# A change to a kernel

A Trainium2 kernel in Tile. Each change is traced through the code before it is run; then its result is given, and at the end why.

## The inputs

From the reference program:

~~~python
D_MODEL = 1024
BATCH = 1
SEQ = 256
DEPTH = 2
MIX_WIDTH = D_MODEL
POOL_WIDTH = MIX_WIDTH // 2
POOL_WINDOWS = (2, 4, 8, 16)
POOL_GROUPS = len(POOL_WINDOWS)
POOL_GC = POOL_WIDTH // POOL_GROUPS
N_HEADS = 4
QK_NOPE = 128
QK_ROPE = 64
V_HEAD = 128
QK_HEAD = QK_NOPE + QK_ROPE
MLA_WIDTH = N_HEADS * V_HEAD
Q_LORA = 384
KV_LORA = 256
ROPE_THETA = 10000.0
SOFTMAX_SCALE = 1.0 / math.sqrt(QK_HEAD)
Q_BLOCK = 128
IN_COLS = POOL_WIDTH + Q_LORA + KV_LORA + QK_ROPE
D_FF = 2816
N_SUBLAYERS = 3
EPS = 1e-6
DEPTH_2 = 1
D_MIX = D_MODEL
D_SSM = D_MIX // 2
D_ATTN = D_MIX - D_SSM
SSM_GROUP = 16
N_SSM_GROUPS = D_SSM // SSM_GROUP
SSM_STATE = 64
DT_MIN = 1e-3
DT_MAX = 1e-1
HEAD_DIM = 64
N_HEADS_2 = D_ATTN // HEAD_DIM
MOBA_BLOCK = 256
MOBA_TOPK = 3
Q_CHUNK = 16
D_FF_2 = -(-8 * D_MODEL // (3 * 256)) * 256
RMS_EPS = 1e-6
_first_inputs = second_inputs
_narrow_inputs = second_inputs
_drawn_inputs = setup_inputs
def setup_inputs(seed=0):
    out = dict(first_inputs(seed))
    for name, value in second_inputs(seed + 1).items():
        if name != "x":
            out[name + "_2"] = value
    return out
def setup_inputs(seed=0):
    import zlib
    import numpy as np
    out = dict(_drawn_inputs(seed))
    spreads = {}
    factors = {'q_a_norm': 3.371, 'ssm_a_re_2': 2.887}
    for name, (base, spread) in spreads.items():
        noise = np.random.default_rng([zlib.crc32(name.encode()), seed]).standard_normal(out[name].shape)
        drawn = base * np.exp(spread * noise) if base else spread * noise
        out[name] = __import__('jax').numpy.asarray(drawn.astype(out[name].dtype))
    for name, factor in factors.items():
        out[name] = (out[name] * factor).astype(out[name].dtype)
    return out
~~~

## The kernel

This version passes the check below. Parts that the changes do not touch are left out, as marked.

~~~python
import math
from contextlib import ExitStack
import numpy as np
import concourse.bass as bass
import concourse.tile as tile
from concourse import mybir
from concourse._compat import with_exitstack
F32 = mybir.dt.float32
F32R = mybir.dt.float32r
I32 = mybir.dt.int32
AF = mybir.ActivationFunctionType
ALU = mybir.AluOpType
AX = mybir.AxisListType
PSUM = bass.MemoryType.PSUM
P = 128
D = 1024
S = 256
F = 2816
NF = F // P
ND = D // P
EPS = 1e-6
NEG = -1.0e30
WCH = 2048
ROWS = {}
_n = 0
for _name, _r in (
    ("c", 8), ("ffn1_norm", 16), ("mix_norm", 16), ("ffn2_norm", 16), ("pool_scale", 8),
    ("q_a_norm", 6), ("kv_a_norm", 4), ("final_norm", 8), ("g_pre_mix_2", 8), ("b_glu_2", 4),
    ("g_ssm_out_2", 4), ("g_attn_out_2", 4), ("g_post_mix_2", 8), ("g_pre_ffn_2", 8),
    ("ssm_d_2", 4), ("ssm_a_re_2", 16), ("ssm_a_im_2", 16), ("ssm_log_dt_2", 16), ("ada_b", 144),
):
    ROWS[_name] = (_n, _r)
    _n += _r
NROWS = -(-_n // P) * P
ADA_PARTS = [(0, 1), (0, 0), (0, 2), (0, 4), (0, 3), (0, 5), (0, 7), (0, 6), (0, 8), (1, 1), (1, 0), (1, 2),
             (1, 4), (1, 3), (1, 5), (1, 7), (1, 6), (1, 8)]
C_ID, C_PERM, C_MASK, C_SEL, C_INV, C_SGN, C_CNT = 0, 128, 256, 640, 644, 645, 646
NCONST = C_CNT + 4 * 16
@with_exitstack
def kernel_body(ctx: ExitStack, tc: tile.TileContext, a: dict, out: bass.AP):
    nc = tc.nc
    dve, act, pool, pe, sp = nc.vector, nc.scalar, nc.gpsimd, nc.tensor, nc.sync
    keep = ctx.enter_context(tc.tile_pool(name="keep", bufs=1))
    wraw = ctx.enter_context(tc.tile_pool(name="wraw", bufs=4))
    whi = ctx.enter_context(tc.tile_pool(name="whi", bufs=3))
    wlo = ctx.enter_context(tc.tile_pool(name="wlo", bufs=2))
    tmp = ctx.enter_context(tc.tile_pool(name="tmp", bufs=2))
    sml = ctx.enter_context(tc.tile_pool(name="sml", bufs=2))
    cur = {}
    early = ExitStack()
    cur["pm"] = early.enter_context(tc.tile_pool(name="pm", bufs=2, space=PSUM))
    cur["ps"] = early.enter_context(tc.tile_pool(name="ps", bufs=4, space=PSUM))
    wada = early.enter_context(tc.tile_pool(name="wada", bufs=1))
    def kt(shape, name, dt=F32):
        return keep.tile(shape, dt, name=name, tag=name)
    def big():
        return cur["pm"].tile([P, 2, 512], F32, name="pmt", tag="pmt")
    def bank(tag="pst", bufs=None):
        return cur["ps"].tile([P, 512], F32, name=tag, tag=tag, bufs=bufs)
    def two():
        return cur["ps"].tile([P, 2, S], F32, name="two", tag="two", bufs=3)
    def mm(o, l, r, st, sp_, shared=False):
        pe.matmul(o, l, r, start=st, stop=sp_, skip_group_check=shared)
    def mm3(o, wh, wl, xh, xl, st, sp_, shared=False):
        mm(o, wh, xh, st, False, shared)
        mm(o, wh, xl, False, False, shared)
        mm(o, wl, xh, False, sp_, shared)
    cst = kt([P, NCONST], "cst")
    sp.dma_start(cst, a["cst"])
    setup = ExitStack()
    first = setup.enter_context(tc.tile_pool(name="first", bufs=1))
    rows = first.tile([P, NROWS // P, P], F32, name="rows", tag="rows")
    sp.dma_start(rows, a["rows"].rearrange("(b p) c -> p b c", p=P))
    posi = first.tile([P, S], I32, name="posi", tag="posi", bufs=1)
    sp.dma_start(posi, a["positions"].to_broadcast([P, S]))
    ident = cst[:, C_ID:C_ID + P]
    perm = cst[:, C_PERM:C_PERM + P]
    mask = cst[:, C_MASK:C_MASK + 384]
    sel4 = cst[:, C_SEL:C_SEL + 4]
    ones = kt([P, P], "ones")
    pool.memset(ones, 1.0)
    cols = kt([P, NROWS], "cols")
    for b in range(NROWS // P):
        t = bank()
        pe.transpose(t[:, :P], rows[:, b, :], ident)
        act.copy(cols[:, b * P:(b + 1) * P], t[:, :P])
    def col(name, i=0, n=None):
        r0, r = ROWS[name]
        n = r if n is None else n
        return cols[:, r0 + i:r0 + i + n]
    c_act = kt([P, 8], "c_act")
    act.activation(c_act, col("c"), AF.Silu)
    mods = [kt([P, 9, 8], f"mod{l}") for l in range(2)]
    stream = []
    def add_w(src, key):
        stream.append((key, src))
    def add_ada(i):
        for k in range(8):
            stream.append(("ada", i, k))
    ada_state = {}
    def ada_step(e):
        _, g, k = e
        raw = wraw.tile([P, WCH], F32, name="raw", tag="raw")
        sp.dma_start(raw, a["ada_w"][g, k])
        if k == 0:
            ada_state["acc"] = wada.tile([P, WCH], F32, name="adacc", tag="adacc", bufs=1)
            dve.tensor_scalar(out=ada_state["acc"], in0=raw, scalar1=c_act[:, 0:1], scalar2=None, op0=ALU.mult)
            return
        acc = ada_state["acc"]
        dve.scalar_tensor_tensor(out=acc, in0=raw, scalar=c_act[:, k:k + 1], in1=acc,
                                 op0=ALU.mult, op1=ALU.add)
        if k < 7:
            return
        pt = bank()
        for s in range(4):
            mm(pt[32 * s:32 * s + 32, :], ones[:, :32], acc[:, s * 512:(s + 1) * 512], True, True)
        row = wada.tile([P, 512], F32, name="adrow", tag="adrow", bufs=1)
        act.copy(row, pt)
        pc = bank()
        for i in range(4):
            mm(pc[:, 4 * i:4 * i + 4], row[:, i * P:(i + 1) * P], sel4, True, True)
        for gi in range(2):
            l, p = ADA_PARTS[2 * g + gi]
# ... lines 124 to 131 left out
    def pump_one():
        e = stream[state["i"]]
        state["i"] += 1
        if e[0] == "ada":
            ada_step(e)
            return
        key, src = e
        n = 1
        for d_ in src.shape[1:]:
            n *= d_
        raw = wraw.tile([P, WCH], F32, name="raw", tag="raw")
        sp.dma_start(raw[:, :n], src)
        h = whi.tile([P, WCH], F32R, name="whi", tag="whi")
        act.copy(h[:, :n], raw[:, :n])
        lo = wlo.tile([P, WCH], F32R, name="wlo", tag="wlo")
        dve.tensor_tensor(out=lo[:, :n], in0=raw[:, :n], in1=h[:, :n].bitcast(F32), op=ALU.subtract)
        ready[key] = (h, lo)
    AHEAD = 2
    def pump_to(key):
        idx = next(j for j in range(len(stream)) if stream[j][0] == key)
        seen = 0
        tgt = idx + 1
        while tgt < len(stream) and seen < AHEAD:
            if stream[tgt][0] != "ada":
                seen += 1
            tgt += 1
        while state["i"] < tgt:
            pump_one()
    def modulation(l, p):
        last = ("ada", ADA_PARTS.index((l, p)) // 2, 7)
        while last in stream[state["i"]:]:
            pump_one()
        return mods[l][:, p, :]
    def weight(key):
        pump_to(key)
        h, lo = ready.pop(key)
        return h, lo
    def mix(wl, al):
        na, nw = len(al), len(wl)
        j = 0
        for i, w in enumerate(wl):
            while j < na and (j * nw) <= i * na:
                stream.append(al[j])
                j += 1
            stream.append(w)
        stream.extend(al[j:])
    def collect(fn, *args):
        k = len(stream)
        fn(*args)
        r = stream[k:]
        del stream[k:]
        return r
    def ffn_gu(tag, w):
        return [((tag, "gu", f), w[f].rearrange("p g k c -> p (g k c)")) for f in range(NF)]
    def ffn_dn(tag, w):
        return [((tag, "dn", d, h), w[d, :, 11 * h:11 * h + 11].rearrange("p f c -> p (f c)"))
                for d in range(ND) for h in range(2)]
    def mix1(l):
        r = [(("m", l, "z", i), a["w_in"][l, i].rearrange("p m k c -> p (m k c)")) for i in range(3)]
        r.append((("m", l, "kv"), a["w_kv_b"][l]))
        r += [(("m", l, "z", i), a["w_in"][l, i].rearrange("p m k c -> p (m k c)")) for i in (3, 4)]
        r += [(("m", l, "q", i), a["w_q_b"][l, i].rearrange("p m k c -> p (m k c)")) for i in range(2)]
        r += [(("m", l, "o", g, i), a["w_out"][l, g, i].rearrange("p m k c -> p (m k c)"))
              for g in range(2) for i in range(2)]
        return r
# ... lines 197 to 226 left out
    pool.memset(ml[:, :, 256:258].bitcast(F32), 0.0)
    def split(hi, lo, src, scale=None, eng=None):
        if scale is None:
            act.copy(hi, src)
            (eng or dve).tensor_tensor(out=lo, in0=src, in1=hi.bitcast(F32), op=ALU.subtract)
        else:
            act.activation(hi, src, AF.Copy, scale=scale)
            dve.scalar_tensor_tensor(out=lo, in0=src, scalar=scale, in1=hi.bitcast(F32),
                                     op0=ALU.mult, op1=ALU.subtract)
    def scaled_gain(name, i, l, part):
        g = sml.tile([P, 8], F32, name="gsc", tag="gsc", bufs=3)
        dve.scalar_tensor_tensor(out=g, in0=modulation(l, part), scalar=1.0, in1=col(name, i, 8),
                                 op0=ALU.add, op1=ALU.mult)
        return g
    def gate_col(l, part, f):
        g = sml.tile([P, 8], F32, name="gate", tag="gate", bufs=3)
        dve.tensor_scalar(out=g, in0=modulation(l, part), scalar1=f, scalar2=None, op0=ALU.mult)
        return g
    def shift_in(l, part):
        m = modulation(l, part).unsqueeze(2)
        act.copy(mh[:, :, 256:257], m)
        dve.tensor_tensor(out=ml[:, :, 256:257], in0=m,
                          in1=mh[:, :, 256:257].bitcast(F32), op=ALU.subtract)
    class SumSq:
        def __init__(self, tag="ssq"):
            self.t = tmp.tile([P, S], F32, name=tag, tag=tag, bufs=2 if tag == "ssq" else 1)
            self.first = True
        def add(self, src, scale=1.0, bias=0.0):
            if self.first:
                act.activation(self.t, src, AF.Square, scale=scale, bias=bias)
                self.first = False
            else:
                q = tmp.tile([P, S], F32, name="sq", tag="sq", bufs=2)
                act.activation(q, src, AF.Square, scale=scale, bias=bias)
                pool.tensor_tensor(out=self.t, in0=self.t, in1=q, op=ALU.add)
        def mean(self, n):
            pt = bank()
            for b in range(2):
                mm(pt[:, b:b + 1], self.t[:, b * P:(b + 1) * P], ones[:, 0:1], True, True)
            v = sml.tile([P, 2], F32, name="msq", tag="msq", bufs=4)
            dve.tensor_scalar(out=v, in0=pt[:, 0:2], scalar1=1.0 / n, scalar2=None, op0=ALU.mult)
            return v
    def rsqrt(v, n=2):
        e = sml.tile([P, n], F32, name="rs_e", tag="rs_e", bufs=4)
        dve.tensor_scalar(out=e, in0=v, scalar1=EPS, scalar2=None, op0=ALU.add)
        u = sml.tile([P, n], F32, name="rs_u", tag="rs_u", bufs=4)
        y = sml.tile([P, n], F32, name="rs_y", tag="rs_y", bufs=6)
        dve.tensor_scalar(out=u.bitcast(I32), in0=e.bitcast(I32), scalar1=1, scalar2=None,
                          op0=ALU.logical_shift_right)
        dve.tensor_scalar(out=y.bitcast(I32), in0=u.bitcast(I32), scalar1=-1.0, scalar2=float(0x5F3759DF),
                          op0=ALU.mult, op1=ALU.add)
        for _ in range(3):
            dve.tensor_tensor(out=u, in0=y, in1=y, op=ALU.mult)
            dve.scalar_tensor_tensor(out=u, in0=u, scalar=-0.5, in1=e, op0=ALU.mult, op1=ALU.mult)
            dve.scalar_tensor_tensor(out=y, in0=u, scalar=1.5, in1=y, op0=ALU.add, op1=ALU.mult)
        return y
    def spread(y):
        dg = tmp.tile([P, S], F32, name="diag", tag="diag", bufs=2)
        for b in range(2):
            dve.tensor_scalar(out=dg[:, b * P:(b + 1) * P], in0=ident, scalar1=y[:, b:b + 1],
                              scalar2=None, op0=ALU.mult)
        pt = bank()
        mm(pt[:, :S], ones, dg, True, True)
        r = tmp.tile([P, S], F32, name="rrep", tag="rrep", bufs=4)
        act.copy(r, pt[:, :S])
        return r
    def over_tokens(r):
        return r.unsqueeze(1).to_broadcast([P, 2, S])
    def ffn_up(tag, r, shifted, gh, gl):
        N = 258 if shifted else 256
        for f in range(NF):
# ... lines 298 to 305 left out
            t = cur["p"].tile([P, 2, S], F32, name="t_gu", tag="t_gu", bufs=2)
            dve.tensor_tensor(out=t, in0=pt[:, :, :S], in1=over_tokens(r), op=ALU.mult)
            sg = tmp.tile([P, S], F32, name="t_s", tag="t_s", bufs=2)
            gg = cur["p"].tile([P, S], F32, name="t_g", tag="t_g", bufs=2)
            if shifted:
                bc = sml.tile([P, 2], F32, name="bc", tag="bc", bufs=3)
# ... lines 312 to 319 left out
    def ffn_down(tag, gh, gl, after):
        for d in range(ND):
            pt = big()
            for h in range(2):
                wh, wl = weight((tag, "dn", d, h))
                for j in range(11):
                    f = 11 * h + j
                    mm3(pt[:, 0, :S], wh[:, j * P:(j + 1) * P], wl[:, j * P:(j + 1) * P],
                        gh[:, f], gl[:, f], f == 0, f == NF - 1)
            after(d, pt[:, 0, :S])
    def residual(gate, gsc, ssq):
        def after(d, pt):
            dve.scalar_tensor_tensor(out=x[:, d], in0=pt, scalar=gate[:, d:d + 1], in1=x[:, d],
                                     op0=ALU.mult, op1=ALU.add)
            ssq.add(x[:, d])
            split(mh[:, d, :S], ml[:, d, :S], x[:, d], gsc[:, d:d + 1])
        return after
    TWO_PI = 2.0 * math.pi
# ... lines 338 to 340 left out
    MAGIC = 1.5 * 2.0 ** 23
    HALF = float(np.float32(math.pi / 2))
    PIF = 3.1415925
    def sincos(ang, sin_out, cos_out, shape, pool_):
# ... lines 345 to 356 left out
        dve.tensor_scalar(out=k, in0=k, scalar1=-1.0, scalar2=HALF, op0=ALU.mult, op1=ALU.add)
        act.activation(cos_out, k, AF.Sin)
    def exp_(dst, src, n, pool_):
        LN2H = 0.693359375
        LN2L = math.log(2.0) - LN2H
        xx, k, r, p_ = pool_([P, n]), pool_([P, n]), pool_([P, n]), pool_([P, n])
        dve.tensor_scalar(out=xx, in0=src, scalar1=-87.0, scalar2=88.0, op0=ALU.max, op1=ALU.min)
        dve.tensor_scalar(out=k, in0=xx, scalar1=1.0 / math.log(2.0), scalar2=None, op0=ALU.mult)
        dve.tensor_scalar(out=k, in0=k, scalar1=MAGIC, scalar2=None, op0=ALU.add)
# ... lines 366 to 377 left out
    xin = first.tile([P, 2, D], F32, name="xin", tag="xin")
    sp.dma_start(xin, a["x"].rearrange("(b p) d -> p b d", p=P))
    for d in range(ND):
        t = bank()
        for b in range(2):
            pe.transpose(t[:, b * P:(b + 1) * P], xin[:, b, d * P:(d + 1) * P], ident)
        act.copy(x[:, d], t[:, :S])
    while state["i"] < 10:
        pump_one()
    gsc = scaled_gain("ffn1_norm", 0, 0, 1)
    for d in range(ND):
        split(mh[:, d, :S], ml[:, d, :S], x[:, d], gsc[:, d:d + 1])
    shift_in(0, 0)
    ssq = SumSq()
    for d in range(ND):
        ssq.add(x[:, d])
    r = spread(rsqrt(ssq.mean(D)))
    cosT = kt([P, S], "cosT")
    sinT = kt([P, S], "sinT")
    def tp(shape):
        return first.tile([P, S], F32, name="ang", tag="ang", bufs=3)
    def rope_tables():
        ang = tp([P, S])
        dve.tensor_copy(ang, posi)
        dve.tensor_scalar(out=ang, in0=ang, scalar1=cst[:, C_INV:C_INV + 1], scalar2=None, op0=ALU.mult)
        sincos(ang, sinT, cosT, [P, S], tp)
        dve.tensor_scalar(out=sinT, in0=sinT, scalar1=cst[:, C_SGN:C_SGN + 1], scalar2=None, op0=ALU.mult)
    LC = 64
    mag = kt([P, 16], "mag")
    w64 = kt([P, 2, 16], "w64")
    c3 = kt([P, 3, 16, 32], "c3")
    ct, st_ = kt([P, 16, LC], "ct"), kt([P, 16, LC], "st")
    def tt(o, i0, i1, op):
        dve.tensor_tensor(out=o, in0=i0, in1=i1, op=op)
    def ssm_tables():
        gp = first
        def t16(shape=None):
            return gp.tile([P, 16], F32, name="t16", tag="t16", bufs=12)
        def n16(name, bufs=1):
            return gp.tile([P, 16], F32, name=name, tag=name, bufs=bufs)
        are, aim = col("ssm_a_re_2"), col("ssm_a_im_2")
        dt_, ang, ex = n16("dt"), n16("th"), n16("ex")
        exp_(dt_, col("ssm_log_dt_2"), 16, t16)
        tt(ang, aim, dt_, ALU.mult)
        tt(ex, are, dt_, ALU.mult)
# ... lines 423 to 441 left out
        cw = gp.tile([P, 2, 16, 32], F32, name="cw", tag="cw")
        sp.dma_start(cw, a["ssm_c_2"])
        ctmp = gp.tile([P, 16, 32], F32, name="ctmp", tag="ctmp")
# ... lines 445 to 492 left out
    def softmax_rows(st, scale, tag):
        sm = cur["p"].tile([P, 384], F32, name="a_sm", tag="a_sm", bufs=2)
        mx = sml.tile([P, 2], F32, name="a_mx", tag="a_mx", bufs=3)
        su = sml.tile([P, 2], F32, name="a_su", tag="a_su", bufs=3)
        blk = ((0, 0, P), (1, P, 384))
        for i, lo, hi in blk:
# ... lines 499 to 501 left out
        for i, lo, hi in blk:
# ... lines 503 to 505 left out
        for i, lo, hi in blk:
# ... lines 507 to 509 left out
    def transposed(sm):
        tpz = bank()
        pe.transpose(tpz[:, 0:128], sm[:, 0:128], ident)
        pe.transpose(tpz[:, 128:256], sm[:, 128:256], ident)
        pe.transpose(tpz[:, 256:384], sm[:, 256:384], ident)
        pt = cur["p"].tile([P, 384], F32, name="a_pt", tag="a_pt", bufs=2)
        act.copy(pt, tpz[:, :384])
        return pt
    def mixer(l, r, ssq_out):
        with tc.tile_pool(name=f"mx{l}", bufs=1) as mp:
            cur["p"] = mp
            def mt(shape, name, dt=F32, bufs=1):
                return mp.tile(shape, dt, name=name, tag=name, bufs=bufs)
            def ztiles(i):
# ... lines 524 to 530 left out
                bc = sml.tile([P, 2], F32, name="bc", tag="bc", bufs=3)
                dve.tensor_copy(bc.unsqueeze(2), pt[:, :, 256:257])
                t = cur["p"].tile([P, 2, S], F32, name="t_gu", tag="t_gu", bufs=2)
                dve.tensor_tensor(out=t, in0=pt[:, :, :S], in1=over_tokens(r), op=ALU.mult)
                return t, bc
            def latent(src, b, g, hi, lo, sq):
                sq.add(src, bias=b)
                f = cur["p"].tile([P, S], F32, name="lat", tag="lat", bufs=2)
                dve.tensor_scalar(out=f, in0=src, scalar1=b, scalar2=g, op0=ALU.add, op1=ALU.mult)
                split(hi, lo, f)
# ... lines 541 to 549 left out
            def rope(src, cosr, sinr, dst):
                pt = bank()
                mm(pt[:, :S], perm, src, True, True)
                t1 = cur["p"].tile([P, S], F32, name="rp1", tag="rp1", bufs=2)
                dve.tensor_tensor(out=t1, in0=pt[:, :S], in1=sinr, op=ALU.mult)
                t2 = cur["p"].tile([P, S], F32, name="rp2", tag="rp2", bufs=2)
                pool.tensor_tensor(out=t2, in0=src, in1=cosr, op=ALU.mult)
                pool.tensor_tensor(out=dst, in0=t1, in1=t2, op=ALU.add)
            t, bc = ztiles(1)
            kr = cur["p"].tile([P, S], F32, name="krf", tag="lat", bufs=2)
# ... lines 560 to 612 left out
            for i in range(2):
                wh, wl = weight(("m", l, "q", i))
                for m in range(3):
# ... lines 616 to 622 left out
                    else:
                        qf = cur["p"].tile([P, S], F32, name="lat", tag="lat", bufs=2)
# ... lines 625 to 628 left out
            for h in range(4):
# ... lines 630 to 639 left out
                mm(po[:, P:S], vt[:, 1, h * P:(h + 1) * P], pt[:, S:384], False, True)
                split(oh[:, h], ol[:, h], po[:, :S])
            ph, pl = mh[:, 0:4, :S], ml[:, 0:4, :S]
            pt = big().rearrange("p b (h s) -> p (b h) s", h=2)
            for g in range(4):
                mm(pt[:, g], pw[:, g], df[:, g], True, True)
                split(ph[:, g], pl[:, g], pt[:, g], col("pool_scale", 4 * l + g, 1))
            gate = gate_col(l, 5, 1.0)
            for g, (sh_, sl_) in enumerate(((ph, pl), (oh, ol))):
                if g == 1:
                    after = residual(gate, scaled_gain("ffn2_norm", 8 * l, l, 7), ssq_out)
                for i in range(2):
                    wh, wl = weight(("m", l, "o", g, i))
                    for m in range(4):
                        d = 4 * i + m
                        if m % 2 == 0:
                            pb = big()
                        pt = pb[:, m % 2, :S]
                        for k in range(4):
                            o = (m * 4 + k) * P
                            mm3(pt, wh[:, o:o + P], wl[:, o:o + P], sh_[:, k], sl_[:, k], k == 0, k == 3)
                        if g == 0:
                            dve.scalar_tensor_tensor(out=x[:, d], in0=pt, scalar=gate[:, d:d + 1],
                                                     in1=x[:, d], op0=ALU.mult, op1=ALU.add)
                        else:
                            after(d, pt)
    rope_tables()
    ssm_tables()
    setup.close()
    for l in range(2):
        for which in (1, 2):
            tag = f"f{which}{l}"
            with tc.tile_pool(name="g" + tag, bufs=1) as gp:
                cur["p"] = gp
                gh = gp.tile([P, NF, S], F32R, name="gh", tag="gh")
                gl = gp.tile([P, NF, S], F32R, name="gl", tag="gl")
                ffn_up(tag, r, True, gh, gl)
                last = which == 2 and l == 1
                if which == 1:
                    gate, gsc = gate_col(l, 2, 0.5), scaled_gain("mix_norm", 8 * l, l, 4)
                else:
                    gate = gate_col(l, 8, 0.5)
                    if not last:
                        gsc = scaled_gain("ffn1_norm", 8, 1, 1)
                    else:
                        gsc = sml.tile([P, 8], F32, name="gsc", tag="gsc", bufs=3)
                        dve.tensor_tensor(out=gsc, in0=col("final_norm"), in1=col("g_pre_mix_2"), op=ALU.mult)
                ssq = SumSq()
                after = residual(gate, gsc, ssq)
                if last:
                    ssf = SumSq("ssf")
                    base = after
                    def after(d, pt, base=base, ssf=ssf):
                        base(d, pt)
                        ssf.add(x[:, d], scale=col("final_norm", d, 1))
                ffn_down(tag, gh, gl, after)
            if not last:
                shift_in(l if which == 1 else 1, 3 if which == 1 else 0)
                r = spread(rsqrt(ssq.mean(D)))
            if which == 1:
                ssq = SumSq()
                mixer(l, r, ssq)
                shift_in(l, 6)
                r = spread(rsqrt(ssq.mean(D)))
    r1 = rsqrt(ssq.mean(D))
    m2 = ssf.mean(D)
    t = sml.tile([P, 2], F32, name="r1sq", tag="r1sq", bufs=1)
    dve.tensor_tensor(out=t, in0=r1, in1=r1, op=ALU.mult)
    dve.tensor_tensor(out=t, in0=t, in1=m2, op=ALU.mult)
    rrcol = rsqrt(t)
    dve.tensor_tensor(out=rrcol, in0=rrcol, in1=r1, op=ALU.mult)
    rr = spread(rrcol)
    r1rep = spread(r1)
    early.close()
    cur["ps"] = ctx.enter_context(tc.tile_pool(name="ps2", bufs=2, space=PSUM))
    with tc.tile_pool(name="b2", bufs=1) as mp:
        cur["p"] = mp
        def mt(shape, name, dt=F32, bufs=1):
            return mp.tile(shape, dt, name=name, tag=name, bufs=bufs)
        def ztiles2(i):
            wh, wl = weight(("b", "z", i))
            wh = wh.rearrange("p (m k c) -> p m k c", m=2, k=8)
            wl = wl.rearrange("p (m k c) -> p m k c", m=2, k=8)
            pt = two()
            for m in range(2):
                for k in range(8):
                    mm3(pt[:, m], wh[:, m, k], wl[:, m, k], mh[:, k, :S], ml[:, k, :S], m == k == 0, k == 7, True)
            return pt
        u_ = mt([P, 4, S], "u")
        for i in range(2):
            dve.tensor_tensor(out=u_[:, 2 * i:2 * i + 2], in0=ztiles2(i), in1=over_tokens(rr), op=ALU.mult)
        ys = mt([P, 4, S], "ys")
        ysh, ysl = mh[:, 0:4, :S], ml[:, 0:4, :S]
        bw = mt([P, 4, 2, P], "bw")
        sp.dma_start(bw, a["ssm_b_2"])
        NCH = S // LC
        def ssm_tile(jt):
            j0 = slice(4 * jt, 4 * jt + 4)
            v = mt([P, 2, 4, NCH, LC], "v", bufs=2)
            for jj in range(4):
                j = 4 * jt + jj
                pb = bank("pb", 2)
                us = u_[32 * jj:32 * jj + 32, jt]
                for c in range(2):
                    pe.matmul(pb[:, c * S:(c + 1) * S], bw[32 * jj:32 * jj + 32, jt, c], us,
                              start=True, stop=True, tile_position=(32 * jj, 0))
                pb4 = pb.rearrange("p (c h s) -> p c h s", c=2, h=NCH)
                cj = ct[:, j].unsqueeze(1).unsqueeze(1).to_broadcast([P, 2, NCH, LC])
                sj = st_[:, j].unsqueeze(1).unsqueeze(1).to_broadcast([P, 2, NCH, LC])
                p2 = mt([P, 2, NCH, LC], "p2", bufs=2)
                vj = v[:, :, jj]
                dve.tensor_tensor(out=vj, in0=pb4, in1=cj, op=ALU.mult)
                dve.tensor_tensor(out=p2, in0=pb4, in1=sj, op=ALU.mult)
                pool.tensor_tensor(out=vj[:, 0], in0=vj[:, 0], in1=p2[:, 1], op=ALU.add)
                pool.tensor_tensor(out=vj[:, 1], in0=vj[:, 1], in1=p2[:, 0], op=ALU.subtract)
            ini = None
            for h in range(NCH):
                for jj in range(4):
                    for c in range(2):
                        j = 4 * jt + jj
                        dve.tensor_tensor_scan(v[:, c, jj, h], mag[:, j:j + 1].to_broadcast([P, LC]),
                                               v[:, c, jj, h], 0.0 if ini is None else ini[:, c, jj:jj + 1],
                                               ALU.mult, ALU.add)
                if h == NCH - 1:
                    break
                e = v[:, :, :, h, LC - 1]
                i1, i2 = mt([P, 2, 4], "i1", bufs=2), mt([P, 2, 4], "i2", bufs=2)
                tt(i1, e, w64[:, 0:1, j0].to_broadcast([P, 2, 4]), ALU.mult)
                tt(i2, e, w64[:, 1:2, j0].to_broadcast([P, 2, 4]), ALU.mult)
                ini = mt([P, 2, 4], "ini", bufs=2)
                tt(ini[:, 0], i1[:, 0], i2[:, 1], ALU.subtract)
                tt(ini[:, 1], i1[:, 1], i2[:, 0], ALU.add)
            po = bank("po", 1)
            for jj in range(4):
                j = 4 * jt + jj
                cj = ct[:, j].unsqueeze(1).unsqueeze(1).to_broadcast([P, 2, NCH, LC])
                sj = st_[:, j].unsqueeze(1).unsqueeze(1).to_broadcast([P, 2, NCH, LC])
                q1 = mt([P, 2, NCH, LC], "q1", bufs=2)
                q2 = mt([P, 2, NCH, LC], "q2", bufs=2)
                pool.tensor_tensor(out=q1, in0=v[:, :, jj], in1=cj, op=ALU.mult)
                pool.tensor_tensor(out=q2, in0=v[:, :, jj], in1=sj, op=ALU.mult)
                q1, q2 = (q.rearrange("p c h s -> p c (h s)") for q in (q1, q2))
                for i, (w, o) in enumerate(((0, q1[:, 0]), (1, q2[:, 1]), (2, q2[:, 0]), (2, q1[:, 1]))):
                    pe.matmul(po[32 * jj:32 * jj + 32, :S], c3[:, w, j], o, start=i == 0, stop=i == 3,
                              tile_position=(0, 32 * jj))
            yp = mt([P, S], "lat", bufs=2)
            dve.scalar_tensor_tensor(out=yp, in0=u_[:, jt], scalar=col("ssm_d_2", jt, 1), in1=po[:, :S],
                                     op0=ALU.mult, op1=ALU.add)
            act.activation(ys[:, jt], yp, AF.Gelu_apprx_tanh)
        for jt in range(4):
            ssm_tile(jt)
        qk = mt([P, 8, S], "qk")
        for i in range(4):
            dve.tensor_tensor(out=qk[:, 2 * i:2 * i + 2], in0=ztiles2(2 + i), in1=over_tokens(rr), op=ALU.mult)
        vt = mt([P, 2, 512], "vt2")
        pv = [two(), two()]
        for i in range(2):
            wh, wl = weight(("b", "v", i))
            for b in range(2):
                for kk in range(4):
                    k = 4 * i + kk
                    xh, xl = mh[:, k, b * P:(b + 1) * P], ml[:, k, b * P:(b + 1) * P]
                    o = kk * 512
                    mm(pv[b].rearrange("p a b -> p (a b)"), xh, wh[:, o:o + 512], k == 0, False)
                    mm(pv[b].rearrange("p a b -> p (a b)"), xl, wh[:, o:o + 512], False, False)
                    mm(pv[b].rearrange("p a b -> p (a b)"), xh, wl[:, o:o + 512], False, k == 7)
        for b in range(2):
            act.activation(vt[:, b], pv[b].rearrange("p a b -> p (a b)"), AF.Copy, scale=rrcol[:, b:b + 1])
        for jt in range(4):
            split(ysh[:, jt], ysl[:, jt], ys[:, jt])
        for d in range(ND):
            dve.scalar_tensor_tensor(out=x[:, d], in0=x[:, d], scalar=col("final_norm", d, 1), in1=r1rep,
                                     op0=ALU.mult, op1=ALU.mult)
        oh, ol = mt([P, 4, S], "oh2", F32R), mt([P, 4, S], "ol2", F32R)
        ssa = SumSq("ssk")
        for hp in range(4):
            po = bank()
            for i in range(2):
                h = 2 * hp + i
                rows_ = slice(64 * i, 64 * i + 64)
                q_, k_ = qk[rows_, hp], qk[rows_, 4 + hp]
                st = bank()
                mm(st[:, 0:P], q_[:, 0:P], k_[:, 0:P], True, True)
                mm(st[:, P:384], q_[:, P:S], k_, True, True)
                pt = transposed(softmax_rows(st, 0.125, "b"))
                pe.matmul(po[rows_, :S], vt[:, 0, h * 64:h * 64 + 64], pt[:, 0:S], start=True, stop=False,
                          tile_position=(0, 64 * i))
                pe.matmul(po[rows_, P:S], vt[:, 1, h * 64:h * 64 + 64], pt[:, S:384], start=False, stop=True,
                          tile_position=(0, 64 * i))
            ssa.add(po[:, :S])
            split(oh[:, hp], ol[:, hp], po[:, :S], col("g_attn_out_2", hp, 1))
        ra = spread(rsqrt(ssa.mean(512)))
        y = mt([P, 8, S], "qk")
        def out_half(g, sh_, sl_, fin):
            for i in range(2):
                wh, wl = weight(("b", "o", g, i))
                for m in range(4):
                    d = 4 * i + m
                    if m % 2 == 0:
                        pb = two()
                    pt = pb[:, m % 2]
                    for k in range(4):
                        o = (m * 4 + k) * P
                        mm3(pt, wh[:, o:o + P], wl[:, o:o + P], sh_[:, k], sl_[:, k], k == 0 and m % 2 == 0, k == 3, True)
                    fin(d, pt)
        out_half(1, oh, ol, lambda d, pt: dve.tensor_tensor(out=y[:, d], in0=pt, in1=ra, op=ALU.mult))
        wh, wl = weight(("b", "glu"))
        yh, yl = mh[:, 4:8, :S], ml[:, 4:8, :S]
        sss = SumSq("ssk")
        for e in range(4):
            if e % 2 == 0:
                pb = two()
            pt = pb[:, e % 2]
            for k in range(4):
                o = (e * 4 + k) * P
                mm3(pt, wh[:, o:o + P], wl[:, o:o + P], ysh[:, k], ysl[:, k], k == 0 and e % 2 == 0, k == 3, True)
            sg = tmp.tile([P, S], F32, name="t_s", tag="t_s", bufs=2)
            act.activation(sg, pt, AF.Sigmoid, bias=col("b_glu_2", e, 1))
            yo = cur["p"].tile([P, S], F32, name="lat", tag="lat", bufs=2)
            dve.tensor_tensor(out=yo, in0=ys[:, e], in1=sg, op=ALU.mult)
            sss.add(yo)
            split(yh[:, e], yl[:, e], yo, col("g_ssm_out_2", e, 1))
        rs = spread(rsqrt(sss.mean(512)))
        ssy = SumSq()
        def fin(d, pt):
            t = cur["p"].tile([P, S], F32, name="lat", tag="lat", bufs=2)
            dve.tensor_tensor(out=t, in0=pt, in1=rs, op=ALU.mult)
            dve.tensor_tensor(out=y[:, d], in0=y[:, d], in1=t, op=ALU.add)
            ssy.add(y[:, d])
        out_half(0, yh, yl, fin)
        rp = spread(rsqrt(ssy.mean(D)))
        ssq = SumSq()
        for d in range(ND):
            t = cur["p"].tile([P, S], F32, name="lat", tag="lat", bufs=2)
            dve.scalar_tensor_tensor(out=t, in0=y[:, d], scalar=col("g_post_mix_2", d, 1), in1=rp,
                                     op0=ALU.mult, op1=ALU.mult)
            dve.tensor_tensor(out=x[:, d], in0=x[:, d], in1=t, op=ALU.add)
            ssq.add(x[:, d])
            split(mh[:, d, :S], ml[:, d, :S], x[:, d], col("g_pre_ffn_2", d, 1))
        r = spread(rsqrt(ssq.mean(D)))
    with tc.tile_pool(name="gf3", bufs=1) as gp:
        cur["p"] = gp
        gh = gp.tile([P, NF, S], F32R, name="gh", tag="gh")
        gl = gp.tile([P, NF, S], F32R, name="gl", tag="gl")
        xt = gp.tile([P, 2, D], F32, name="xt", tag="xt")
        gpost = gp.tile([P, D], F32, name="gpost", tag="gpost")
        sp.dma_start(gpost, a["g_post_ffn_2"].to_broadcast([P, D]))
        ffn_up("f3", r, False, gh, gl)
        for b in range(2):
            for dg in range(2):
                t = bank()
                for i in range(4):
                    d = 4 * dg + i
                    pe.transpose(t[:, i * P:(i + 1) * P], x[:, d, b * P:(b + 1) * P], ident)
                act.copy(xt[:, b, dg * 512:(dg + 1) * 512], t)
        sq4 = sml.tile([P, 2, 2], F32, name="sq4", tag="sq4", bufs=1)
        accs = []
        for h in range(2):
# ... lines 898 to 909 left out
            for b in range(2):
                jk = gp.tile([P, 512], F32, name="jk", tag="t_gu", bufs=2)
                act.activation(jk, pt[b], AF.Square, accum_out=sq4[:, b, h:h + 1])
        ms = sml.tile([P, 2], F32, name="ms", tag="ms", bufs=1)
# ... lines 914 to 917 left out
        for h in range(2):
            hs = slice(h * 512, h * 512 + 512)
            for b in range(2):
                t = gp.tile([P, 512], F32, name="fo", tag="t_gu", bufs=2)
# ... lines 922 to 943 left out
def _tiles(w, order):
    K = w.shape[0]
    w = w[:, order] if order is not None else w
    M = w.shape[1]
    return w.reshape(K // P, P, M // P, P).transpose(2, 1, 0, 3)
def _pairs(t, n):
    m, p, k, c = t.shape
    return np.ascontiguousarray(t.reshape(m // n, n, p, k, c).transpose(0, 2, 1, 3, 4))
def _layout(i):
# ... lines 953 to 967 left out
    def gu(g, u):
        return np.ascontiguousarray(np.stack([_tiles(g, None), _tiles(u, None)], axis=2))
    def dn(w):
        return np.ascontiguousarray(_tiles(w, None))
# ... lines 972 to 987 left out
        kv.append(np.concatenate([kk, vv], axis=1))
    r["w_kv_b"] = np.stack(kv)
    def wo(w):
        t = _tiles(w, None).reshape(2, 4, P, 2, 4, P)
        return np.ascontiguousarray(t.transpose(3, 0, 2, 1, 4, 5))
# ... lines 993 to 996 left out
    r["w_glu_2"] = np.ascontiguousarray(_tiles(i["w_glu_2"][0], None).transpose(1, 0, 2, 3))
    r["gu_2"] = gu(i["w_gate_2"][0], i["w_up_2"][0])
    r["dn_2"] = np.ascontiguousarray(i["w_down_2"][0].reshape(NF, P, 2, 512).transpose(2, 1, 0, 3))
    sb = np.zeros((P, 4, 2, P), np.float32)
    sc = np.zeros((P, 2, 16, 32), np.float32)
    for c, (nb, nc_) in enumerate((("ssm_b_re_2", "ssm_c_re_2"), ("ssm_b_im_2", "ssm_c_im_2"))):
        for g in range(32):
            j, e = g // 2, g % 2
            p0 = 32 * (j % 4) + 16 * e
            sb[p0:p0 + 16, j // 4, c, 64 * e:64 * e + 64] = i[nb][0, g].T
            sc[64 * e:64 * e + 64, c, j, 16 * e:16 * e + 16] = i[nc_][0, g].T
    r["ssm_b_2"] = sb
    r["ssm_c_2"] = sc
    return r
def kernel(**inputs):
    import concourse.bacc as _bacc
    from concourse.bass_utils import run_bass_kernel_spmd as _run
    arrays = _layout({n: np.asarray(v) for n, v in inputs.items()})
    nc = _bacc.Bacc("TRN2", target_bir_lowering=False, num_devices=1)
    aps = {n: nc.dram_tensor(f"in_{n}_dram", v.shape, mybir.dt.from_np(v.dtype), kind="ExternalInput").ap()
           for n, v in arrays.items()}
    out = nc.dram_tensor("out_0_dram", (S, D), F32, kind="ExternalOutput").ap()
    with tile.TileContext(nc, schedule_with_timeline_sim=True) as tc:
        kernel_body(tc, aps, out)
    res = _run(nc, [{f"in_{n}_dram": v for n, v in arrays.items()}], core_ids=[0])
    return res.results[0]["out_0_dram"].reshape(1, S, D)
~~~

## The check

Each version is built for the chip and then run in the instruction-level simulator with its race detector on. The run must end, and the outputs must be finite and agree with the reference within bounds. A version can fail by a data race, a semaphore race, a deadlock, NaN or inf, wrong values, a read of memory that it has not written, or a refusal by the build. The simulator fills memory that was never written with NaN and refuses most reads of bytes that still belong to an earlier tile. Tile gives a tile its slot at its first write; tiles of one tag take their slots in the order in which the code first writes them, while other ready work may be reordered; a deadlock over slots is found when the kernel is built.

## Change 1, to the kernel above

~~~diff
--- before.py
+++ after.py
@@ -48,11 +48,14 @@
     sml = ctx.enter_context(tc.tile_pool(name="sml", bufs=2))
     cur = {}
     early = ExitStack()
-    cur["pm"] = early.enter_context(tc.tile_pool(name="pm", bufs=2, space=PSUM))
-    cur["ps"] = early.enter_context(tc.tile_pool(name="ps", bufs=4, space=PSUM))
     wada = early.enter_context(tc.tile_pool(name="wada", bufs=1))
     def kt(shape, name, dt=F32):
         return keep.tile(shape, dt, name=name, tag=name)
+    def psum_phase(name, nbig):
+        st = ExitStack()
+        cur["pm"] = st.enter_context(tc.tile_pool(name="pm" + name, bufs=nbig, space=PSUM))
+        cur["ps"] = st.enter_context(tc.tile_pool(name="ps" + name, bufs=8 - 2 * nbig, space=PSUM))
+        return st
     def big():
         return cur["pm"].tile([P, 2, 512], F32, name="pmt", tag="pmt")
     def bank(tag="pst", bufs=None):
@@ -65,6 +68,7 @@
         mm(o, wh, xh, st, False, shared)
         mm(o, wh, xl, False, False, shared)
         mm(o, wl, xh, False, sp_, shared)
+    banks = psum_phase("f10", 2)
     cst = kt([P, NCONST], "cst")
     sp.dma_start(cst, a["cst"])
     setup = ExitStack()
@@ -90,6 +94,8 @@
         return cols[:, r0 + i:r0 + i + n]
     c_act = kt([P, 8], "c_act")
     act.activation(c_act, col("c"), AF.Silu)
+    c_rep = kt([P, 8, 32], "c_rep")
+    dve.tensor_copy(c_rep, c_act.unsqueeze(2).to_broadcast([P, 8, 32]))
     mods = [kt([P, 9, 8], f"mod{l}") for l in range(2)]
     stream = []
     def add_w(src, key):
@@ -103,17 +109,28 @@
         raw = wraw.tile([P, WCH], F32, name="raw", tag="raw")
         sp.dma_start(raw, a["ada_w"][g, k])
         if k == 0:
-            ada_state["acc"] = wada.tile([P, WCH], F32, name="adacc", tag="adacc", bufs=1)
-            dve.tensor_scalar(out=ada_state["acc"], in0=raw, scalar1=c_act[:, 0:1], scalar2=None, op0=ALU.mult)
-            return
+            if g == 0:
+                ada_state["acc"] = bank()
+            else:
+                ada_state["acc"] = wada.tile([P, WCH], F32, name="adacc", tag="adacc", bufs=1)
         acc = ada_state["acc"]
-        dve.scalar_tensor_tensor(out=acc, in0=raw, scalar=c_act[:, k:k + 1], in1=acc,
-                                 op0=ALU.mult, op1=ALU.add)
+        if g == 0:
+            for s in range(4):
+                mm(acc[32 * s:32 * s + 32, :], c_rep[:, k], raw[:, s * 512:(s + 1) * 512], k == 0, k == 7)
+        else:
+            for c in (slice(0, 1024), slice(1024, 2048)):
+                if k == 0:
+                    dve.tensor_scalar(out=acc[:, c], in0=raw[:, c], scalar1=c_act[:, 0:1], scalar2=None, op0=ALU.mult)
+                else:
+                    dve.scalar_tensor_tensor(out=acc[:, c], in0=raw[:, c], scalar=c_act[:, k:k + 1], in1=acc[:, c],
+                                             op0=ALU.mult, op1=ALU.add)
         if k < 7:
             return
-        pt = bank()
-        for s in range(4):
-            mm(pt[32 * s:32 * s + 32, :], ones[:, :32], acc[:, s * 512:(s + 1) * 512], True, True)
+        pt = acc
+        if g > 0:
+            pt = bank()
+            for s in range(4):
+                mm(pt[32 * s:32 * s + 32, :], ones[:, :32], acc[:, s * 512:(s + 1) * 512], True, True)
         row = wada.tile([P, 512], F32, name="adrow", tag="adrow", bufs=1)
         act.copy(row, pt)
         pc = bank()
@@ -142,9 +159,11 @@
         raw = wraw.tile([P, WCH], F32, name="raw", tag="raw")
         sp.dma_start(raw[:, :n], src)
         h = whi.tile([P, WCH], F32R, name="whi", tag="whi")
-        act.copy(h[:, :n], raw[:, :n])
         lo = wlo.tile([P, WCH], F32R, name="wlo", tag="wlo")
-        dve.tensor_tensor(out=lo[:, :n], in0=raw[:, :n], in1=h[:, :n].bitcast(F32), op=ALU.subtract)
+        for c0 in range(0, n, 1024):
+            c = slice(c0, min(n, c0 + 1024))
+            act.copy(h[:, c], raw[:, c])
+            dve.tensor_tensor(out=lo[:, c], in0=raw[:, c], in1=h[:, c].bitcast(F32), op=ALU.subtract)
         ready[key] = (h, lo)
     AHEAD = 2
     def pump_to(key):
@@ -382,16 +401,16 @@
         for b in range(2):
             pe.transpose(t[:, b * P:(b + 1) * P], xin[:, b, d * P:(d + 1) * P], ident)
         act.copy(x[:, d], t[:, :S])
+    ssq = SumSq()
+    for d in range(ND):
+        ssq.add(x[:, d])
+    r = spread(rsqrt(ssq.mean(D)))
     while state["i"] < 10:
         pump_one()
     gsc = scaled_gain("ffn1_norm", 0, 0, 1)
     for d in range(ND):
         split(mh[:, d, :S], ml[:, d, :S], x[:, d], gsc[:, d:d + 1])
     shift_in(0, 0)
-    ssq = SumSq()
-    for d in range(ND):
-        ssq.add(x[:, d])
-    r = spread(rsqrt(ssq.mean(D)))
     cosT = kt([P, S], "cosT")
     sinT = kt([P, S], "sinT")
     def tp(shape):
@@ -666,9 +685,14 @@
     rope_tables()
     ssm_tables()
     setup.close()
+    ssq = None
     for l in range(2):
         for which in (1, 2):
             tag = f"f{which}{l}"
+            if ssq is not None:
+                banks = psum_phase(tag, 3)
+                shift_in(l, 0 if which == 1 else 6)
+                r = spread(rsqrt(ssq.mean(D)))
             with tc.tile_pool(name="g" + tag, bufs=1) as gp:
                 cur["p"] = gp
                 gh = gp.tile([P, NF, S], F32R, name="gh", tag="gh")
@@ -693,14 +717,16 @@
                         base(d, pt)
                         ssf.add(x[:, d], scale=col("final_norm", d, 1))
                 ffn_down(tag, gh, gl, after)
-            if not last:
-                shift_in(l if which == 1 else 1, 3 if which == 1 else 0)
+            banks.close()
+            if which == 1:
+                banks = psum_phase(f"m{l}", 2)
+                shift_in(l, 3)
                 r = spread(rsqrt(ssq.mean(D)))
-            if which == 1:
                 ssq = SumSq()
                 mixer(l, r, ssq)
-                shift_in(l, 6)
-                r = spread(rsqrt(ssq.mean(D)))
+                banks.close()
+    early.close()
+    cur["ps"] = ctx.enter_context(tc.tile_pool(name="ps2", bufs=2, space=PSUM))
     r1 = rsqrt(ssq.mean(D))
     m2 = ssf.mean(D)
     t = sml.tile([P, 2], F32, name="r1sq", tag="r1sq", bufs=1)
@@ -710,8 +736,6 @@
     dve.tensor_tensor(out=rrcol, in0=rrcol, in1=r1, op=ALU.mult)
     rr = spread(rrcol)
     r1rep = spread(r1)
-    early.close()
-    cur["ps"] = ctx.enter_context(tc.tile_pool(name="ps2", bufs=2, space=PSUM))
     with tc.tile_pool(name="b2", bufs=1) as mp:
         cur["p"] = mp
         def mt(shape, name, dt=F32, bufs=1):
@@ -730,7 +754,7 @@
             dve.tensor_tensor(out=u_[:, 2 * i:2 * i + 2], in0=ztiles2(i), in1=over_tokens(rr), op=ALU.mult)
         ys = mt([P, 4, S], "ys")
         ysh, ysl = mh[:, 0:4, :S], ml[:, 0:4, :S]
-        bw = mt([P, 4, 2, P], "bw")
+        bw = mt([P, 4, 2, 2, P], "bw")
         sp.dma_start(bw, a["ssm_b_2"])
         NCH = S // LC
         def ssm_tile(jt):
@@ -739,10 +763,10 @@
             for jj in range(4):
                 j = 4 * jt + jj
                 pb = bank("pb", 2)
-                us = u_[32 * jj:32 * jj + 32, jt]
+                kr = slice(64 * (jj // 2), 64 * (jj // 2) + 64)
                 for c in range(2):
-                    pe.matmul(pb[:, c * S:(c + 1) * S], bw[32 * jj:32 * jj + 32, jt, c], us,
-                              start=True, stop=True, tile_position=(32 * jj, 0))
+                    pe.matmul(pb[:, c * S:(c + 1) * S], bw[kr, jt, jj % 2, c], u_[kr, jt],
+                              start=True, stop=True, tile_position=(64 * (jj // 2), 0))
                 pb4 = pb.rearrange("p (c h s) -> p c h s", c=2, h=NCH)
                 cj = ct[:, j].unsqueeze(1).unsqueeze(1).to_broadcast([P, 2, NCH, LC])
                 sj = st_[:, j].unsqueeze(1).unsqueeze(1).to_broadcast([P, 2, NCH, LC])
@@ -770,26 +794,27 @@
                 tt(ini[:, 0], i1[:, 0], i2[:, 1], ALU.subtract)
                 tt(ini[:, 1], i1[:, 1], i2[:, 0], ALU.add)
             po = bank("po", 1)
+            q2 = mt([P, 2, 4, NCH, LC], "q2", bufs=1)
             for jj in range(4):
                 j = 4 * jt + jj
                 cj = ct[:, j].unsqueeze(1).unsqueeze(1).to_broadcast([P, 2, NCH, LC])
                 sj = st_[:, j].unsqueeze(1).unsqueeze(1).to_broadcast([P, 2, NCH, LC])
-                q1 = mt([P, 2, NCH, LC], "q1", bufs=2)
-                q2 = mt([P, 2, NCH, LC], "q2", bufs=2)
-                pool.tensor_tensor(out=q1, in0=v[:, :, jj], in1=cj, op=ALU.mult)
-                pool.tensor_tensor(out=q2, in0=v[:, :, jj], in1=sj, op=ALU.mult)
-                q1, q2 = (q.rearrange("p c h s -> p c (h s)") for q in (q1, q2))
-                for i, (w, o) in enumerate(((0, q1[:, 0]), (1, q2[:, 1]), (2, q2[:, 0]), (2, q1[:, 1]))):
-                    pe.matmul(po[32 * jj:32 * jj + 32, :S], c3[:, w, j], o, start=i == 0, stop=i == 3,
+                pool.tensor_tensor(out=q2[:, :, jj], in0=v[:, :, jj], in1=sj, op=ALU.mult)
+                pool.tensor_tensor(out=v[:, :, jj], in0=v[:, :, jj], in1=cj, op=ALU.mult)
+            for i, (w, o) in enumerate(((0, v[:, 0]), (1, q2[:, 1]), (2, q2[:, 0]), (2, v[:, 1]))):
+                for jj in range(4):
+                    pe.matmul(po[32 * jj:32 * jj + 32, :S], c3[:, w, 4 * jt + jj],
+                              o[:, jj].rearrange("p h s -> p (h s)"), start=i == 0, stop=i == 3,
                               tile_position=(0, 32 * jj))
             yp = mt([P, S], "lat", bufs=2)
             dve.scalar_tensor_tensor(out=yp, in0=u_[:, jt], scalar=col("ssm_d_2", jt, 1), in1=po[:, :S],
                                      op0=ALU.mult, op1=ALU.add)
             act.activation(ys[:, jt], yp, AF.Gelu_apprx_tanh)
-        for jt in range(4):
-            ssm_tile(jt)
+        ssm_tile(0)
         qk = mt([P, 8, S], "qk")
         for i in range(4):
+            if i == 2:
+                ssm_tile(1)
             dve.tensor_tensor(out=qk[:, 2 * i:2 * i + 2], in0=ztiles2(2 + i), in1=over_tokens(rr), op=ALU.mult)
         vt = mt([P, 2, 512], "vt2")
         pv = [two(), two()]
@@ -805,15 +830,17 @@
                     mm(pv[b].rearrange("p a b -> p (a b)"), xh, wl[:, o:o + 512], False, k == 7)
         for b in range(2):
             act.activation(vt[:, b], pv[b].rearrange("p a b -> p (a b)"), AF.Copy, scale=rrcol[:, b:b + 1])
-        for jt in range(4):
-            split(ysh[:, jt], ysl[:, jt], ys[:, jt])
         for d in range(ND):
-            dve.scalar_tensor_tensor(out=x[:, d], in0=x[:, d], scalar=col("final_norm", d, 1), in1=r1rep,
-                                     op0=ALU.mult, op1=ALU.mult)
+            t = mt([P, S], "lat", bufs=2)
+            act.activation(t, x[:, d], AF.Copy, scale=col("final_norm", d, 1))
+            pool.tensor_tensor(out=x[:, d], in0=t, in1=r1rep, op=ALU.mult)
         oh, ol = mt([P, 4, S], "oh2", F32R), mt([P, 4, S], "ol2", F32R)
+        ao = qk
         ssa = SumSq("ssk")
         for hp in range(4):
-            po = bank()
+            if hp < 2:
+                ssm_tile(2 + hp)
+            po = two().rearrange("p a b -> p (a b)")
             for i in range(2):
                 h = 2 * hp + i
                 rows_ = slice(64 * i, 64 * i + 64)
@@ -827,8 +854,11 @@
                 pe.matmul(po[rows_, P:S], vt[:, 1, h * 64:h * 64 + 64], pt[:, S:384], start=False, stop=True,
                           tile_position=(0, 64 * i))
             ssa.add(po[:, :S])
-            split(oh[:, hp], ol[:, hp], po[:, :S], col("g_attn_out_2", hp, 1))
+            act.copy(ao[:, hp], po[:, :S])
         ra = spread(rsqrt(ssa.mean(512)))
+        for hp in range(4):
+            tt(ao[:, hp], ao[:, hp], ra, ALU.mult)
+            split(oh[:, hp], ol[:, hp], ao[:, hp], col("g_attn_out_2", hp, 1))
         y = mt([P, 8, S], "qk")
         def out_half(g, sh_, sl_, fin):
             for i in range(2):
@@ -842,7 +872,9 @@
                         o = (m * 4 + k) * P
                         mm3(pt, wh[:, o:o + P], wl[:, o:o + P], sh_[:, k], sl_[:, k], k == 0 and m % 2 == 0, k == 3, True)
                     fin(d, pt)
-        out_half(1, oh, ol, lambda d, pt: dve.tensor_tensor(out=y[:, d], in0=pt, in1=ra, op=ALU.mult))
+        out_half(1, oh, ol, lambda d, pt: act.copy(y[:, d], pt))
+        for jt in range(4):
+            split(ysh[:, jt], ysl[:, jt], ys[:, jt])
         wh, wl = weight(("b", "glu"))
         yh, yl = mh[:, 4:8, :S], ml[:, 4:8, :S]
         sss = SumSq("ssk")
@@ -855,16 +887,15 @@
                 mm3(pt, wh[:, o:o + P], wl[:, o:o + P], ysh[:, k], ysl[:, k], k == 0 and e % 2 == 0, k == 3, True)
             sg = tmp.tile([P, S], F32, name="t_s", tag="t_s", bufs=2)
             act.activation(sg, pt, AF.Sigmoid, bias=col("b_glu_2", e, 1))
-            yo = cur["p"].tile([P, S], F32, name="lat", tag="lat", bufs=2)
-            dve.tensor_tensor(out=yo, in0=ys[:, e], in1=sg, op=ALU.mult)
-            sss.add(yo)
-            split(yh[:, e], yl[:, e], yo, col("g_ssm_out_2", e, 1))
+            tt(ys[:, e], ys[:, e], sg, ALU.mult)
+            sss.add(ys[:, e])
         rs = spread(rsqrt(sss.mean(512)))
+        for e in range(4):
+            tt(ys[:, e], ys[:, e], rs, ALU.mult)
+            split(yh[:, e], yl[:, e], ys[:, e], col("g_ssm_out_2", e, 1))
         ssy = SumSq()
         def fin(d, pt):
-            t = cur["p"].tile([P, S], F32, name="lat", tag="lat", bufs=2)
-            dve.tensor_tensor(out=t, in0=pt, in1=rs, op=ALU.mult)
-            dve.tensor_tensor(out=y[:, d], in0=y[:, d], in1=t, op=ALU.add)
+            tt(y[:, d], y[:, d], pt, ALU.add)
             ssy.add(y[:, d])
         out_half(0, yh, yl, fin)
         rp = spread(rsqrt(ssy.mean(D)))
@@ -997,13 +1028,13 @@
     r["w_glu_2"] = np.ascontiguousarray(_tiles(i["w_glu_2"][0], None).transpose(1, 0, 2, 3))
     r["gu_2"] = gu(i["w_gate_2"][0], i["w_up_2"][0])
     r["dn_2"] = np.ascontiguousarray(i["w_down_2"][0].reshape(NF, P, 2, 512).transpose(2, 1, 0, 3))
-    sb = np.zeros((P, 4, 2, P), np.float32)
+    sb = np.zeros((P, 4, 2, 2, P), np.float32)
     sc = np.zeros((P, 2, 16, 32), np.float32)
     for c, (nb, nc_) in enumerate((("ssm_b_re_2", "ssm_c_re_2"), ("ssm_b_im_2", "ssm_c_im_2"))):
         for g in range(32):
             j, e = g // 2, g % 2
             p0 = 32 * (j % 4) + 16 * e
-            sb[p0:p0 + 16, j // 4, c, 64 * e:64 * e + 64] = i[nb][0, g].T
+            sb[p0:p0 + 16, j // 4, j % 2, c, 64 * e:64 * e + 64] = i[nb][0, g].T
             sc[64 * e:64 * e + 64, c, j, 16 * e:16 * e + 16] = i[nc_][0, g].T
     r["ssm_b_2"] = sb
     r["ssm_c_2"] = sc
~~~

### Trace

1. Hunks in order.
 - PSUM pools move from `early` into `psum_phase(name, nbig)`: `pmt` takes 2·nbig banks, `pst` takes 8−2·nbig.
 - `c_rep` [P,8,32] is new in `keep`.
 - `ada_step` accumulates group 0 in a `bank()`; later groups work in halves of 1024.
 - `pump_one` splits `whi`/`wlo` in 1024-column chunks.
 - The first `ssq`/`spread` moves before the first pump.
 - The layer loop opens and closes phases; `early.close()` moves before `r1`.
 - `bw` becomes [P,4,2,2,P] with 64-row matmuls; `_layout` follows.
 - `q1` goes, `q2` becomes one [P,2,4,NCH,LC] slot, `v` is multiplied in place, and the `po` matmuls are reordered.
 - `ssm_tile` calls are interleaved with attention; x scaling moves to act and pool.
 - Attention `po` comes from `two()`, `ao = qk`, `ra` and `rs` are applied before the splits, and the `ys` splits come later.

2. PSUM counts. Phases with nbig=2: 4+4=8 banks. With nbig=3: 6+2=8. `ps2`: `pst` 2, `two` 3, `pb` 2, `po` 1, so 8. Does a pool open while another is alive? f10 closes after `ffn_down`, m0 opens and closes around the mixer, then f20, f11, m1, f21, each closed before the next; f21 closes before `early.close()` and `ps2`. In an nbig=3 phase an ada tail needs `pt`, then `pc`: `act.copy(row, pt)` frees the first without the second, so two slots suffice. `mean` and `spread` each take one.

3. Loop semantics. First trip: `ssq = None` skips the reopening, and `r` is the early one. l=0, which=1: `shift_in(0,3)`, mixer. which=2: phase f20, `shift_in(0,6)`, `r` from the mixer's `ssq`. l=1, which=1: `shift_in(1,0)`, the same part as the old `shift_in(1, 0)` after l=0. l=1, which=2: `shift_in(1,6)`. After the last one nothing rewrites `ssq`, so `r1` uses the f21 sums. The moved first `SumSq` reads only `x[:, d]`, which is written just above. Equal.

4. Ada group 0. k=0: `acc=bank()`, four matmuls with start True to partitions 0, 32, 64, 96. k=3: start False. k=7: stop True. Could one start erase another's sum in the same bank? The Trainium skill's PSUM page says the zero region is the bank times the written 32-partition quadrants and that groups in different quadrants are independent; each output has M=32, so exactly one quadrant. Every start is at k=0 of its own quadrant. The value is Σ_k Σ_p c[p,k]·raw, the same as the ones-matmul of the old `acc`. `c_rep[:, k]` is [128,32] F32, and raw slices are 512 wide, one bank. `c_rep` is written in full by `dve.tensor_copy` before the stream. Some `ada_step` lines after `for gi` are left out, but they consume `pc`, built as before.

5. Groups g>0. k=0 writes both halves with `tensor_scalar`; k=1..7 add; `if k < 7: return` now covers k=0 as well. `acc` covers 0..2047. The `adacc` slot is released by the four ones-matmuls, traced at k=7 before the next group's k=0. No cycle.

6. `pump_one` chunks. n=2048: (0,1024),(1024,2048). n=1408: (0,1024),(1024,1408). All n columns are written in `h` and `lo`. Can the third `lo` on two slots block chunk two of `h`? The act copy reads only `raw`, and `lo` waits on matmuls of an older weight already in `h`/`lo`. Those need nothing newer, so there is no cycle.

7. `bw`. Host: `sb[p0.., j//4, j%2, ...]` with p0=32(j%4)+16e. Kernel, jj=3: `kr` is 64..127, index 1. Rows 96..127 hold j%4=3; rows 64..95 at index 1 are zero, because j%4=2 goes to index 0. jj=0: rows 0..63, index 0, rows 32..63 zero. Correct sums. `u_[kr, jt]` is fully written by two `ztiles2`. The row position is 0 or 64, matching the operands' start partition. Each `pb` tile receives one row tile only, since every jj takes its own `pb`. The DMA source shape [128,4,2,2,128] equals the tile shape, contiguous per partition.

8. SSM output. Is `v` destroyed before `q2` reads it? Pool issues `q2[:, :, jj] = v·sj`, then `v = v·cj`, with the WAR tracked on the same tile; both are elementwise on the same partitions, so the Q7 core split does not matter. Matmul terms: w0·v[:,0], w1·q2[:,1], w2·q2[:,0], w2·v[:,1], the same four as before. `o[:, jj]` is [P,NCH,LC] contiguous, merging to 256. The four jj groups are open together in `po`, with starts at i=0 in four distinct quadrants; step 4's rule covers it. How the group check treats interleaved quadrants is not visible, since these calls do not set `skip_group_check`; the hardware rule gives it no ground for refusal.

9. Slots in b2. `q2` bufs 1: tile jt+1's first write waits for jt's matmuls, all traced earlier. `po` bufs 1 is released by `yp`. `v` has two. Attention `po` in `two`: both `pv` are drained by the `vt` activations first, and one `po` lives per hp beside `st` and `tpz` on two `pst`. `y` shares tag `qk` with bufs 1: its first write, `act.copy(y[:, d], pt)`, follows matmuls on `oh`/`ol`, whose splits are the last readers of `ao`. Release precedes need.

10. `ao = qk`. At hp=1 `ao[:, 1]` overwrites q of heads 2 and 3, whose score matmuls come earlier in the same trip. k sits at 4+hp, untouched by hp≤3. No later q is lost.

11. `ys` and `mh`. `ysh` is mh[:,0:4], formerly read by z and v weights; the splits now come after `out_half(1)`, still after all `mh` reads and before glu reads `ysh`. All four `ssm_tile` calls are done by hp=1, so `ys` is full. The glu gate then overwrites `ys[:, e]` after the splits read it; `sss.add` reads before the `rs` multiply, which depends on that sum.
 Normalisation: `ra` and `rs` vary per token only, so scaling before the matmul equals scaling after. `fin` has one PSUM input. Weight call order is unchanged: z0,1, z2..5, v, o1, glu, o0.

12. x scaling: `act.activation(..., Copy, scale=[P,1])`, then pool on SBUF operands only; legal, same product. `r1rep` was spread earlier, and `rrep` has four slots.

13. Space, b2, bytes per partition: u 4096, ys 4096, bw 8192, v 16384, p2 4096, i1/i2/ini 192, q2 8192, lat 2048, qk 8192, vt2 4096, oh2+ol2 8192, a_sm+a_pt 6144: 73920. Weights 32768+24576+16384=73728. tmp 14336. sml about 1152. Keep as visible, with x 8192 and mh+ml 16512: about 47800, `c_rep` included. Total about 210936 against about 208 KiB. It fits by about 2 KiB, though left-out lines may add a persistent tile. Growth in b2 is only `bw`'s 4096, because `q2` at 8192 equals the old `q1`+`q2`. The gf phases reach about 198 to 201 thousand bytes. This is the narrowest margin.

14. Weighing. No printed line gives a wrong value, an unwritten read, a race or a slot cycle. The riskiest new access is the set of four open groups in one bank (`acc` and `po`), closed by `start` being True only at k=0 or i=0 in each separate quadrant. Residual risks, in the order met: a refusal by the builder over space in b2, then one by the group check. The forecast is a pass.

Verdict before the run: it passes the check (chance of passing: 77 in 100).

### Result

The version passed the check.

## Why change 1 passed

A near version was refused by the build:

~~~text
ValueError: Not enough space for pool "b2" with 76.1875 kb per partition, max_allocated=0 in MemoryType.SB. There was 74.03125 kb per partition left
  Pool allocated at kernel.py:739
  line 1051, in kernel: kernel_body(tc, aps, out)
~~~

From that version to this one:

~~~diff
--- before.py
+++ after.py
@@ -836,5 +836,5 @@
             pool.tensor_tensor(out=x[:, d], in0=t, in1=r1rep, op=ALU.mult)
         oh, ol = mt([P, 4, S], "oh2", F32R), mt([P, 4, S], "ol2", F32R)
-        ao = mt([P, 4, S], "ao")
+        ao = qk
         ssa = SumSq("ssk")
         for hp in range(4):
~~~

The version could most easily have broken on SBUF space in `b2`. The rule comes from the message: the pool must fit in the bytes left per partition, 74.03125 KiB, or 75808 bytes.

The near version asked for 76.1875 KiB, or 78016 bytes, 2208 too many. Its only difference is `ao = mt([P, 4, S], "ao")`, a tag of its own costing 4·256·4 = 4096 bytes. With `ao = qk` the request is 78016 − 4096 = 73920, leaving 1888 bytes. The code gives the same 73920 when the tiles of `b2` are added up.

Sharing must also keep the data right. `act.copy(ao[:, hp], po[:, :S])` overwrites query slot `hp` only after both heads of that trip have read it through `q_`; later trips read higher slots, and keys sit at `4 + hp`. `y = mt([P, 8, S], "qk")` is first written after the output matmuls, which follow the last `split` that reads `ao`.

The change had already taken room by doubling `bw` from 4096 to 8192. The other risk, four sums open in one bank, holds because each `start` falls in its own 32-partition quadrant, which the Trainium skill's PSUM page treats as independent on trn2. A run on the chip is not run.

The trace in hindsight. The forecast was right. Step 13 decided it: its b2 sum of 73920 bytes recounts, and equals the near version's 78016 less the 4096 of `ao`. Its margin of about 2 KiB is 1888 bytes by the message, so the left-out lines add little beyond the estimate. Step 10 supplied the other half, that `ao[:, 1]` overwrites only queries already read.

Step 8's doubt about the check of interleaved quadrants, and step 13's about space, are settled by the pass. Step 13's totals for `keep` and the gf phases rested partly on left-out lines, and step 4 on left-out lines after `for gi`.

To carry over. When a change enlarges one tile of a nearly full SBUF pool and puts another value in an existing tile to make room, add up the pool in bytes, then check that each overwritten slice has had its last read.
